# A change to a kernel

A Trainium2 kernel in raw Bass. Each change is traced through the code before it is run; then its result is given, and at the end why.

## The inputs

From the reference program:

~~~python
D_MODEL = 1024
BATCH = 1
SEQ = 512
DEPTH = 1
HEAD_DIM = 64
A_HEADS = 8
A_WIDTH = A_HEADS * HEAD_DIM
DECAY_LORA = 64
ICLR_LORA = 64
GATE_LORA = 160
GN_EPS = 64e-5
B_HEADS = 8
B_WIDTH = B_HEADS * HEAD_DIM
MOBA_BLOCK = 256
MOBA_TOP_K = 3
MOBA_Q_CHUNK = 16
FFN_HIDDEN = ((8 * D_MODEL // 3 + 255) // 256) * 256
RMS_EPS = 1e-6
SHIFT_WIDTH = 3 * A_WIDTH + DECAY_LORA + ICLR_LORA + GATE_LORA
PROJ_WIDTH = SHIFT_WIDTH + 3 * B_WIDTH + 2 * D_MODEL
kernel_name = "hybrid_rwkv7_moba_gated_block"
_drawn_inputs = setup_inputs
def setup_inputs(seed: int = 0) -> dict:
    key = jax.random.key(seed)
    ks = jax.random.split(key, 22)
    L = DEPTH
    f32 = jnp.float32
    def nrm(k, shape, scale):
        return jax.random.normal(k, shape, f32) * scale
    return {
        "x": nrm(ks[0], (BATCH, SEQ, D_MODEL), 1.0),
        "norm_mix_g": 1.0 + nrm(ks[1], (L, D_MODEL), 0.02),
        "w_in": nrm(ks[2], (L, D_MODEL, PROJ_WIDTH), D_MODEL ** -0.5),
        "mu_shift": jax.random.uniform(ks[3], (L, SHIFT_WIDTH), f32),
        "w0": jax.random.uniform(ks[4], (L, A_WIDTH), f32, -6.0, 0.0),
        "w_decay_up": nrm(ks[5], (L, DECAY_LORA, A_WIDTH), 0.5 * DECAY_LORA ** -0.5),
        "a0": nrm(ks[6], (L, A_WIDTH), 0.5),
        "w_iclr_up": nrm(ks[7], (L, ICLR_LORA, A_WIDTH), ICLR_LORA ** -0.5),
        "w_gate_up": nrm(ks[8], (L, GATE_LORA, A_WIDTH), GATE_LORA ** -0.5),
        "k_k": 0.85 + nrm(ks[9], (L, A_WIDTH), 0.05),
        "k_a": 1.0 + nrm(ks[10], (L, A_WIDTH), 0.05),
        "r_k": nrm(ks[11], (L, A_HEADS, HEAD_DIM), 0.1),
        "ln_x_w": 1.0 + nrm(ks[12], (L, A_WIDTH), 0.02),
        "ln_x_b": nrm(ks[13], (L, A_WIDTH), 0.02),
        "w_up_a": nrm(ks[14], (L, A_WIDTH, D_MODEL), A_WIDTH ** -0.5),
        "w_up_b": nrm(ks[15], (L, B_WIDTH, D_MODEL), B_WIDTH ** -0.5),
        "w_o": nrm(ks[16], (L, D_MODEL, D_MODEL), D_MODEL ** -0.5),
        "norm_ffn_g": 1.0 + nrm(ks[17], (L, D_MODEL), 0.02),
        "w_ffn_in": nrm(ks[18], (L, D_MODEL, 2 * FFN_HIDDEN), D_MODEL ** -0.5),
        "w_ffn_out": nrm(ks[19], (L, FFN_HIDDEN, D_MODEL), FFN_HIDDEN ** -0.5),
        "norm_final_g": 1.0 + nrm(ks[20], (D_MODEL,), 0.02),
    }
def setup_inputs(seed=0):
    import zlib
    import numpy as np
    out = dict(_drawn_inputs(seed))
    spreads = {}
    factors = {'norm_mix_g': 3.801,
     'w_decay_up': 7.212,
     'k_k': 27.079,
     'k_a': 3.041,
     'ln_x_w': 61.998,
     'ln_x_b': 59.278,
     'norm_ffn_g': 11.659,
     'norm_final_g': 8.763}
    for name, (base, spread) in spreads.items():
        noise = np.random.default_rng([zlib.crc32(name.encode()), seed]).standard_normal(out[name].shape)
        drawn = base * np.exp(spread * noise) if base else spread * noise
        out[name] = __import__('jax').numpy.asarray(drawn.astype(out[name].dtype))
    for name, factor in factors.items():
        out[name] = (out[name] * factor).astype(out[name].dtype)
    return out
~~~

## The kernel

This version passes the check below. Parts that the changes do not touch are left out, as marked.

~~~python
from contextlib import ExitStack
import concourse.bass as bass
from concourse import mybir
F32 = mybir.dt.float32
F32R = mybir.dt.float32r
U32 = mybir.dt.uint32
ALU = mybir.AluOpType
ACT = mybir.ActivationFunctionType
AX = mybir.AxisListType
P = 128
D = 1024
T = 512
# ... lines 13 to 16 left out
NP_ = AW // P
# ... lines 18 to 39 left out
U_UP = 43
U_WO = 51
U_FI = 59
CLASSIC = 4
TURNS = (FT - CLASSIC) // 3
U_MID = U_FI + 2 * CLASSIC
U_FO = U_MID + 2 * TURNS
N_UNITS = U_FO + FT
TH = T // 2
KH = KD // 2
N_SHIFT = 15
WO_ORDER = [2, 3, 0, 1]
LAST = 3
LAST_DOWN = 4
RKV_TILE = [4, 5, 6, 7, 0, 1, 2, 3, 8, 9, 10, 11]
VB_BANK = [7, 0, 5, 6]
SHIFT_BANK = [0, 5, 4, 5, 4, 5, 6, 7, 4, 5, 0, 1, 4, 5, 4]
FILL_BANK = [7, 3]
ROW = 4 * T
NRAW = 2
NSPL = 4
LEAD = 3
PC = {}
_at = 0
for _n, _k in (("mu", 12), ("mu_wa", 1), ("mu_g", 2), ("w0", 4), ("a0", 4), ("k_k", 4), ("k_a", 4),
               ("r_k", 4), ("ln_w", 4), ("ln_b", 4), ("g_mix", 8)):
    PC[_n] = (_at, _k)
    _at += _k
NPAR = _at
def build(nc, x, norm_mix_g, w_in, mu_shift, w0, w_decay_up, a0, w_iclr_up, w_gate_up, k_k, k_a, r_k,
          ln_x_w, ln_x_b, w_up_a, w_up_b, w_o, norm_ffn_g, w_ffn_in, w_ffn_out, norm_final_g, out):
    xd = x[0].rearrange("(t p) d -> p t d", p=P)
    outd = out[0].rearrange("(t p) d -> p t d", p=P)
    w_in, w_up_a, w_up_b, w_o = w_in[0], w_up_a[0], w_up_b[0], w_o[0]
    w_ffn_in, w_ffn_out = w_ffn_in[0], w_ffn_out[0]
    with ExitStack() as ctx:
        at = [(nc.sbuf_base + 31) // 32 * 32]
        def sb(name, shape, dt=F32):
            t = nc.alloc_sbuf_tensor_at(name, shape, dt, offset=at[0])
            n = 4
            for s in shape[1:]:
                n *= s
            at[0] += (n + 31) // 32 * 32
            assert at[0] <= nc.sbuf_usable_end, (name, at[0])
            return t
        def sem(name):
            return ctx.enter_context(nc.semaphore(name))
        PS = ctx.enter_context(nc.psum_tensor("PS", [P, 8, 512], F32))
        ident = sb("ident", [P, P])
        blk1 = sb("blk1", [P, P])
        par = sb("par", [P, NPAR])
        qk_dram = nc.dram_tensor("qk_scratch", (2 * NP_, P, T), F32).ap()
        m_dram = nc.dram_tensor("m_scratch", (NQ, NP_ * 2 * TT, QB, QB), F32).ap()
        t_dram = nc.dram_tensor("t_scratch", (NQ, NP_ * 2 * TT, QB, QB), F32).ap()
        omka = sb("omka", [P, 4])
        omu = sb("omu", [P, 16])
        ss = sb("ss", [P, 3, TT])
# ... lines 97 to 102 stand in the diff
        wraw = sb("wraw", [P, NRAW, 1024])
        w_hi = sb("w_hi", [P, NSPL, 1024], F32R)
        w_lo = sb("w_lo", [P, NSPL, 1024], F32R)
        base = at[0]
        assert base % ROW == 0
        yaT_hi = sb("yaT_hi", [P, NP_, T], F32R)
        yaT_lo = sb("yaT_lo", [P, NP_, T], F32R)
        mixers = at[0]
        at[0] = base
        lmix = sb("lmix", [P, 3, 512])
        assert at[0] <= mixers
        at[0] = base
        stage = sb("stage", [P, 2, NP_, T])
        at[0] = mixers
        xt = sb("xt", [P, TT, D])
        xn = sb("xn", [P, TT, D])
        junk = sb("junk", [P, D])
        prow = sb("prow", [P, P])
        tmpi = sb("tmpi", [P, P])
        at[0] = mixers
        MT_rb = sb("MT_rb", [P, NH, 2, P])
        LK_rk = sb("LK_rk", [P, NH, 2, P])
        v_at = at[0]
        at[0] = mixers
        rkvT = sb("rkvT", [P, 12, T])
        assert mixers + 8 * T * 4 == v_at
        gate_at = at[0]
        wupg = sb("wupg", [GH, 2, AW])
        gdT = sb("gdT", [GH, 2, T])
        gates_end = at[0]
        at[0] = gate_at
        gT = sb("gT", [P, NP_, T])
        assert at[0] == gates_end
        m_si = sb("m_si", [P, 2, P])
        lora_at = at[0]
        wupda = sb("wupda", [P, AW])
        loraT = sb("loraT", [P, T])
        resets = sb("resets", [P, T])
        at[0] = lora_at
        V_tok = sb("V_tok", [P, AW])
        B_tok_at = at[0]
        B_tok = sb("B_tok", [P, AW])
        K_tok = sb("K_tok", [P, AW])
        kkE_at = at[0]
        kkE_R = sb("kkE_R", [P, NP_, TT, 2, P])
        Bt_at = at[0]
        Bt = sb("Bt", [P, NP_, T])
        Kt = sb("Kt", [P, NP_, T])
        rk = sb("rk", [P, NP_, T])
        x63 = sb("x63", [P, NP_, TT])
        gmid = sb("gmid", [P, NP_, TT])
        gg = sb("gg", [P, NP_, TT])
        ysum = sb("ysum", [P, NH])
        yvar = sb("yvar", [P, NH])
        scratch = at[0]
        at[0] = base
        sq = sb("sq", [P, NP_, T])
        kk = sb("kk", [P, NP_, T])
        at[0] = scratch
        sg = sb("sg", [P, NP_, T])
        X = sb("X", [P, NP_, T])
        at[0] = scratch
        Mfull = sb("Mfull", [P, NP_, 2, TT, P])
        inverse_at = at[0]
        at[0] = scratch
        Tc = sb("Tc", [P, NP_, 2, TT, QB])
        TTc = sb("TTc", [P, NP_, 2, TT, QB])
        U_sb = sb("U_sb", [P, NH, HD])
        TmT = sb("TmT", [P, NH, P])
        S_sb = sb("S_sb", [P, NP_, HD])
        S_tmp = sb("S_tmp", [P, NP_, HD])
        assert at[0] <= inverse_at
# ... lines 175 to 180 stand in the diff
        G_sb = PR[:, 0].rearrange("p h (two d) -> p (h two) d", two=2)
        Tm = sb("Tm", [P, NH, HD])
        yc = sb("yc", [P, NH, HD])
        yT = sb("yT", [P, NP_, P])
        ysq = yT[:].rearrange("p a (b d) -> p (a b) d", d=HD)
        dist = sb("dist", [P, T])
        dtmp = sb("dtmp", [P, T])
        top = (nc.sbuf_usable_end - TT * AW * 4) // 32 * 32
        assert at[0] <= top, (at[0], top)
        at[0] = top
        V_b = sb("V_b", [P, TT, AW])
        at[0] = top
        aT = sb("aT", [P, NP_, T])
        at[0] = mixers
        obT_hi = sb("obT_hi", [P, NP_, T], F32R)
        obT_lo = sb("obT_lo", [P, NP_, T], F32R)
        mixed = at[0]
        PT = sb("PT", [P, 2, TT, P])
        nmax = sb("nmax", [P, 2, 2])
        rsum = sb("rsum", [P, 2, 2])
        rrec = sb("rrec", [P, 2, 2])
        assert at[0] <= gate_at
        at[0] = B_tok_at
        alibi = sb("alibi", [P, 2, T])
        assert at[0] <= kkE_at
        at[0] = kkE_at
        sc = sb("sc", [P, 2, 2, T])
        Pr = sb("Pr", [P, 2, 2, T])
        assert at[0] == Bt_at
        qk_at = at[0]
        qk_raw01 = sb("qk_raw01", [P, 2, 2, T])
        qk_hi01 = sb("qk_hi01", [P, 2, 2, T], F32R)
        at[0] = qk_at
        qk_lo01 = sb("qk_lo01", [P, 2, 2, T], F32R)
        at[0] = mixed
        mixT_hi = sb("mixT_hi", [P, KD, T], F32R)
        mixT_lo = sb("mixT_lo", [P, KD, T], F32R)
        gmul = sb("gmul", [P, 2, 2, T])
        msum = sb("msum", [P, 2, T])
        mix_end = at[0]
        at[0] = base
        hid = sb("hid", [P, FT, T])
        ring_at = at[0]
        hS = sb("hS", [P, 4, 2, KH, TH], F32R)
        pair_a = sb("pair_a", [P, 2, 1024])
        pair_b0 = sb("pair_b0", [P, 1024])
        assert at[0] <= base + 2 * FT * T * 4
        at[0] = ring_at
        hid_hi = sb("hid_hi", [P, NSPL, T], F32R)
        hid_lo = sb("hid_lo", [P, NSPL, T], F32R)
        gfin = sb("gfin", [P, D])
        assert at[0] <= ring_at + 8 * KH * TH * 4
        at[0] = base + 12 * T * 4
        hsum = sb("hsum", [P, 5, KH, TH])
        assert at[0] <= ring_at
        at[0] = base + 2 * FT * T * 4
        x2 = sb("x2", [P, TT, D])
        pair_b1 = sb("pair_b1", [P, 1024])
# ... lines 239 to 245 left out
        vs = sb("vs", [P, TH])
        c21 = sb("c21", [P, TH])
        c11 = sb("c11", [P, TH])
        u4s = sb("u4s", [P, TH])
        wgate = [pair_a[:, 0, :], pair_b0[:]]
        wup = [pair_a[:, 1, :], pair_b1[:]]
        at[0] = mix_end
        gates = sb("gates", [P, KD, 2, T])
        assert at[0] <= top
        qk_at = at[0]
        qk_raw23 = sb("qk_raw23", [P, 2, 2, T])
        qk_hi23 = sb("qk_hi23", [P, 2, 2, T], F32R)
        assert at[0] <= top
        at[0] = qk_at
        qk_lo23 = sb("qk_lo23", [P, 2, 2, T], F32R)
        qk_raw, qk_hi, qk_lo = [[t[:, p] for t in two for p in range(2)]
                                for two in ((qk_raw01, qk_raw23), (qk_hi01, qk_hi23), (qk_lo01, qk_lo23))]
        at[0] = base
        xn2 = sb("xn2", [P, TT, D])
        junk2 = sb("junk2", [P, D])
        gffn = sb("gffn", [P, D])
        at[0] = base
        x3 = sb("x3", [P, TT, D])
        fin = sb("fin", [P, TT, D])
        junk3 = sb("junk3", [P, D])
        xg3 = sb("xg3", [P, D // 2])
        w_loaded = [sem(f"w_loaded{i}") for i in range(NRAW)]
        w_hi_ready = sem("w_hi_ready")
        w_lo_ready = sem("w_lo_ready")
        w_used = sem("w_used")
        prow_zero = sem("prow_zero")
        warm_set = sem("warm_set")
        par_loaded_pool = sem("par_loaded_pool")
        par_loaded_sp = sem("par_loaded_sp")
        x_loaded = [sem(f"x_loaded{i}") for i in range(TT)]
        lora_w_loaded = sem("lora_w_loaded")
        gate_w_loaded = sem("gate_w_loaded")
        consts = sem("consts")
        par_T = sem("par_T")
        par_ready = sem("par_ready")
        omka_ready = sem("omka_ready")
        ss_ready = sem("ss_ready")
        ms_ready = sem("ms_ready")
        std_ready = sem("std_ready")
        rstd_ready = sem("rstd_ready")
        xn_ready = sem("xn_ready")
        xT_ready = sem("xT_ready")
        hhi_ready = sem("hhi_ready")
        hlo_ready = sem("hlo_ready")
        tm_ready = sem("tm_ready")
        mixed_ready = sem("mixed_ready")
        omu_ready = sem("omu_ready")
        r_scaled = sem("r_scaled")
        lora_ready = sem("lora_ready")
        zeros_ready = sem("zeros_ready")
        pool_order = sem("pool_order")
        dve_order = sem("dve_order")
        kkf_sq = sem("kkf_sq")
# ... lines 304 to 310 stand in the diff
        sg_ready = sem("sg_ready")
        a_ready = sem("a_ready")
        X_ready = sem("X_ready")
        gmid_ready = sem("gmid_ready")
        P_ready = sem("P_ready")
        E_ready = sem("E_ready")
        B_ready = sem("B_ready")
        kkE_ready = sem("kkE_ready")
        amix_ready = sem("amix_ready")
        kp_ready = sem("kp_ready")
        Kt_ready = sem("Kt_ready")
        R_ready = sem("R_ready")
        rk_ready = sem("rk_ready")
        gg_ready = sem("gg_ready")
        m_mm = sem("m_mm")
        m_even_ready = sem("m_even_ready")
        m_odd_ready = sem("m_odd_ready")
        m_stored = sem("m_stored")
        m_loaded = sem("m_loaded")
        T_eye = sem("T_eye")
        T_done = sem("T_done")
        t_stored = sem("t_stored")
        t_loaded = sem("t_loaded")
        TTc_ready = sem("TTc_ready")
        T_zeros = sem("T_zeros")
        T_placed = sem("T_placed")
        score_zeros = sem("score_zeros")
        score_mm = sem("score_mm")
        score_ready = sem("score_ready")
        tok_mm = sem("tok_mm")
        tok_ready = sem("tok_ready")
        pr_mm = sem("pr_mm")
        pr_ready = sem("pr_ready")
        zz_mm = sem("zz_mm")
        T_ready = sem("T_ready")
        g_mm = sem("g_mm")
        G_ready = sem("G_ready")
        u_mm = sem("u_mm")
        U_ready = sem("U_ready")
        s_mm = sem("s_mm")
        S_ready = sem("S_ready")
        bonus_mm = sem("bonus_mm")
        bonv_ready = sem("bonv_ready")
        gate_mm = sem("gate_mm")
        gate_ready = sem("gate_ready")
        y_mm = sem("y_mm")
        yc_ready = sem("yc_ready")
        ysq_ready = sem("ysq_ready")
        yvar_ready = sem("yvar_ready")
        ystd_ready = sem("ystd_ready")
        yrstd_ready = sem("yrstd_ready")
        yn_ready = sem("yn_ready")
        yT_mm = sem("yT_mm")
        yT_ready = sem("yT_ready")
        ya_ready = sem("ya_ready")
        yahi_ready = sem("yahi_ready")
        yalo_ready = sem("yalo_ready")
# ... lines 368 to 417 left out
        def pc(name, i=0, n=None):
            o, k = PC[name]
            return par[:, o + i:o + i + (k if n is None else n)]
# ... lines 421 to 426 left out
        param_rows = ((mu_shift[0, 0:1536], "mu", P), (mu_shift[0, C_WD:C_WD + P], "mu_wa", P),
                      (mu_shift[0, C_GD:C_GD + GL], "mu_g", GH), (w0[0], "w0", P), (a0[0], "a0", P),
                      (k_k[0], "k_k", P), (k_a[0], "k_a", P), (r_k[0].rearrange("h d -> (h d)"), "r_k", P),
# ... lines 430 to 592 left out
        def _(pool):
# ... lines 594 to 626 left out
            def keys(p):
                pool.wait_ge(kk_ready, p + 1)
                pool.wait_ge(a_ready, p + 1)
                link(pool.tensor_tensor(Bt[:, p, :], kk[:, p, :], aT[:, p, :], ALU.mult))
                pool.wait_ge(E_ready, p + 1)
                pool.tensor_tensor(Bt[:, p, :], Bt[:, p, :], Kt[:, p, :], ALU.mult).then_inc(B_ready, 1)
            def rows(p):
# ... lines 634 to 639 left out
                pool.tensor_tensor(kkE_R[:, p, :, 1, :], by_chunk(rkvT[:, p, :]), kkE_R[:, p, :, 1, :], ALU.mult)\
                    .then_inc(R_ready, 1)
                pool.wait_ge(amix_ready, p + 1)
                pool.tensor_tensor(rk[:, p, :], aT[:, p, :], rkvT[:, NP_ + p, :], ALU.mult).then_inc(kp_ready, 1)
# ... lines 644 to 652 left out
            for p in range(NP_):
                pool.wait_ge(r_scaled, p + 1)
                pool.tensor_tensor(rk[:, p, :], rk[:, p, :], rkvT[:, p, :], ALU.mult).then_inc(rk_ready, 1)
# ... lines 656 to 689 left out
            def after_y3(c):
# ... lines 691 to 695 left out
                link(pool.tensor_tensor(yT[:], yT[:], rk[:, :, cs], ALU.add))
# ... lines 697 to 719 left out
            with pool.Fori(0, KD // 2) as i:
                for j in range(2):
                    pool.wait_ge(gmul_ready, 2 * i + j + 3)
                    pool.tensor_tensor(msum[:, j, :], gmul[:, j, 0, :], gmul[:, j, 1, :], ALU.add)\
                        .then_inc(msum_ready, 1)
            first, second = slice(0, TH), slice(TH, T)
            def h_raw(dst, kh, cols_):
                ks = slice(KH * kh, KH * kh + KH)
                pool.tensor_tensor(hsum[:, dst], hT_hi[:, ks, cols_].bitcast(F32), hT_lo[:, ks, cols_].bitcast(F32),
                                   ALU.add).then_inc(hsum_ready, 1)
# ... lines 730 to 735 left out
            h_comb(2, 1, 0, 1, ALU.add)
# ... lines 737 to 742 left out
        def _(act):
# ... lines 744 to 751 left out
            def squares(src, junk_, which, t, ready, tile=None):
# ... lines 753 to 756 left out
                act.activation(junk_[:], src[:, tile, :], ACT.Square, accum_out=ss[:, which, t:t + 1])\
                   .then_inc(ss_ready, 1)
            def std(k):
                act.wait_ge(ms_ready, k + 1)
                act.activation(rstd[:, k // TT, k % TT:k % TT + 1], ss[:, k // TT, k % TT:k % TT + 1], ACT.Sqrt)\
                   .then_inc(std_ready, 1)
            act.wait_ge(warm_set, 1)
            act.activation(warm[:, 1:2], warm[:, 0:1], ACT.Sqrt)
            for t in range(TT):
                squares(xt, junk, 0, t, (x_loaded[t], 16))
                if t:
                    std(t - 1)
            std(TT - 1)
            for u in range(2):
                split_hi(u, u)
            def h_hi(which, name):
                for k in range(KD):
                    act.wait_ge(xT_ready, which * KD + k + 1)
                    if which == 0 and k == 0:
                        act.wait_ge(par_ready, 1)
                    act.activation(hT_hi[:, k, :], PS[:, k, :], ACT.Copy, scale=pc(name, k, 1))\
                       .then_inc(hhi_ready, 1)
            h_hi(0, "g_mix")
            split_hi(2, 2)
            def keep_part(u):
                np_ = GH if 0 < u < U_RKV else P
                act.wait_ge(w_used, u + 1)
                if u == 0:
                    act.wait_ge(omu_ready, 1)
                if u < U_RKV:
                    dst, i = lmix[0:np_, u, :], 12 + u
                else:
                    dst, i = rkvT[:, RKV_TILE[u - U_RKV], :], RKV_TILE[u - U_RKV]
                act.activation(dst, PS[0:np_, SHIFT_BANK[u], :], ACT.Copy, scale=omu[0:np_, i:i + 1])\
                   .then_inc(tm_ready, 1)
            def lora_inputs():
                act.wait_ge(mixed_ready, U_LORA + 1)
                act.activation(loraT[0:HD, :], lmix[0:HD, 0, :], ACT.Tanh)
                act.activation(loraT[HD:P, :], lmix[HD:P, 0, :], ACT.Copy).then_inc(lora_ready, 1)
            def gate_inputs():
                act.wait_ge(mixed_ready, U_LORA + 3)
                act.activation(gdT[:], lmix[0:GH, 1:3, :], ACT.Sigmoid).then_inc(lora_ready, 1)
            def sigmoids(p):
                act.wait_ge(z_mm, p + 1)
                act.activation(sg[:, p, :], PS[:, 2 + 4 * (p % 2), :], ACT.Sigmoid, bias=pc("w0", p, 1))\
                   .then_inc(sg_ready, 1)
                act.wait_ge(za_mm, p + 1)
                act.activation(aT[:, p, :], PS[:, 3 + 4 * (p % 2), :], ACT.Sigmoid, bias=pc("a0", p, 1))\
                   .then_inc(a_ready, 1)
            def key_squares(p):
                act.wait_ge(mixed_ready, U_RKV + p + 1)
                act.activation(sq[:, p, :], rkvT[:, NP_ + p, :], ACT.Square, scale=pc("k_k", p, 1)).then_inc(kkf_sq, 1)
            def by_chunk(t):
                return t.rearrange("p (a b) -> p a b", b=P)
            def exps(p):
                if p == 0:
                    act.wait_ge(X_ready, NP_)
                    act.activation(gmid[:], x63[:], ACT.Exp, scale=-CDEC).then_inc(gmid_ready, 1)
                act.wait_ge(P_ready, p + 1)
                act.activation(kkE_R[:, p, :, 1, :], by_chunk(X[:, p, :]), ACT.Exp, scale=-CDEC)
# ... lines 817 to 824 stand in the diff
                    act.wait_ge(omka_ready, 1)
                act.activation(aT[:, p, :], aT[:, p, :], ACT.Identity, bias=omka[:, p:p + 1], scale=pc("k_a", p, 1))\
                   .then_inc(amix_ready, 1)
            def row_scale(p):
                act.wait_ge(R_ready, p + 1)
                act.activation(rkvT[:, p, :], rkvT[:, p, :], ACT.Copy, scale=pc("r_k", p, 1)).then_inc(r_scaled, 1)
            def m_even(p):
                act.wait_ge(m_mm, 2 * p + 1)
                act.activation(Mfull[:, p, 0].rearrange("p c s -> p (c s)"), PS[:, 2 + 4 * (p % 2), :], ACT.Copy)\
                   .then_inc(m_even_ready, 1)
            def tokens(c):
                for i, (dst, bank) in enumerate(((V_tok, 2), (B_tok, 3), (K_tok, 0))[0:3 if c < TT - 1 else 1]):
                    act.wait_ge(tok_mm, 3 * c + i + 1)
                    if c and i == 0:
                        act.wait_ge(s_mm, c)
                        act.wait_ge(y_mm, c)
                    act.activation(dst[:], PS[:, bank, :], ACT.Copy).then_inc(tok_ready, 1)
            def join_32(c, half):
                lo, hi = slice(HD * half, HD * half + QB), slice(HD * half + QB, HD * half + HD)
                act.wait_ge(zz_mm, 4 * c + half + 1)
                act.wait_ge(T_placed, c + 1)
                if half == 0:
                    act.activation(Tm[hi, :, lo], PS[hi, 6, 0:256].rearrange("p (h c) -> p h c", c=QB), ACT.Copy)
                act.activation(TmT[lo, :, hi], PS[lo, 6 + half, 256:512].rearrange("p (h c) -> p h c", c=QB),
                               ACT.Copy).then_inc(T_ready, 1)
            def join_64(c, half):
                act.wait_ge(zz_mm, 4 * c + 2 + half + 1)
                act.activation(TmT[0:HD, 4 * half:4 * half + 4, HD:P],
                               PS[0:HD, 6 + half, 0:256].rearrange("p (h d) -> p h d", d=HD), ACT.Copy)\
                   .then_inc(T_ready, 1)
            def minus_u(c):
                for half in range(2):
                    act.wait_ge(u_mm, 2 * c + half + 1)
                    if c:
                        act.wait_ge(s_mm, c)
                        act.wait_ge(y_mm, c)
                    act.activation(U_sb[:, 4 * half:4 * half + 4, :],
                                   PS[:, 6 + half, 0:256].rearrange("p (h d) -> p h d", d=HD), ACT.Copy,
                                   scale=-1.0).then_inc(U_ready, 1)
            def gate_out(p):
                if p == 0:
                    act.wait_ge(gate_mm, 1)
                act.activation(gT[:, p, :], PS[:, 1 + p, :], ACT.Copy).then_inc(gate_ready, 1)
            def ystd(c):
                act.wait_ge(yvar_ready, c + 1)
                act.activation(yvar[:], yvar[:], ACT.Sqrt).then_inc(ystd_ready, 1)
            def y_affine(c):
                act.wait_ge(yT_mm, c + 1)
                if c:
                    act.wait_ge(yalo_ready, c)
                for p in range(NP_):
                    ins = act.activation(yT[:, p, :], cols(1, "p (a b) -> p a b", b=P)[:, p, :], ACT.Identity,
                                         bias=pc("ln_b", p, 1), scale=pc("ln_w", p, 1))
                ins.then_inc(yT_ready, 1)
            def ya_hi(c):
                act.wait_ge(ya_ready, c + 1)
                if c == TT - 1:
                    for i in range(2):
                        act.wait_ge(qk_stored[i], 16 * NP_)
                act.activation(yaT_hi[:, :, c * P:(c + 1) * P], yT[:], ACT.Copy).then_inc(yahi_ready, 1)
            for u in range(N_SHIFT):
                if u == N_SHIFT - 2:
                    keep_part(u)
                split_hi(u + LEAD, u + LEAD)
                if u == 2:
                    lora_inputs()
                if u == 4:
                    gate_inputs()
                if 4 <= u < 8:
# ... lines 894 to 906 stand in the diff
                    for p in range(u - 10, u - 8):
                        a_mix(p)
                if u != N_SHIFT - 2:
                    keep_part(u)
                if u >= 13:
                    for p in range(2 * (u - 13), 2 * (u - 13) + 2):
                        row_scale(p)
                if u in (3, 4):
                    sigmoids(2 * (u - 3))
                    sigmoids(2 * (u - 3) + 1)
            for j in range(4):
                split_hi(U_VB + j + LEAD, U_VB + j + LEAD)
                if j == 1:
                    for p in range(NP_):
                        gate_out(p)
            act.wait_ge(kp_ready, NP_)
            for t in range(TT):
                if t < TT - 1:
                    act.wait_ge(vb_mm, t + 1)
                else:
                    act.wait_ge(w_used, U_VB + 4)
                act.activation(V_b[:, t, :], PS[:, VB_BANK[t], :], ACT.Copy).then_inc(vb_ready, 1)
            def fill_out(n):
                act.wait_ge(w_used, U_QK + n + 1)
                if n >= 2:
                    act.wait_ge(qk_stored[n % 2], 16 * (n // 2))
                act.activation(stage[:, n % 2, :, T - P:T], cols(FILL_BANK[n % 2], "p (a b) -> p a b", b=P), ACT.Copy,
                               scale=1.0 if n % 2 else -HD ** -0.5).then_inc(fill_ready, 1)
            def pair_hi(p):
                act.wait_ge(qk_loaded[p], 16)
                act.activation(qk_hi[p], qk_raw[p], ACT.Copy).then_inc(qkhi_ready, 1)
            for c in range(TT):
                split_hi(U_QK + 2 * c + LEAD, U_QK + 2 * c + LEAD)
                fill_out(2 * c)
                tokens(c)
                if c:
                    y_affine(c - 1)
                join_32(c, 0)
                join_32(c, 1)
                join_64(c, 0)
                join_64(c, 1)
                if c:
                    ya_hi(c - 1)
                minus_u(c)
                if c + 1 < TT:
                    split_hi(U_QK + 2 * c + 1 + LEAD, U_QK + 2 * c + 1 + LEAD)
                else:
                    pair_hi(0)
                fill_out(2 * c + 1)
                if c + 1 < TT:
                    ystd(c)
            act.activation(warm[:, 1:2], warm[:, 0:1], ACT.Exp)
            split_hi(U_GATE + LEAD - 1, U_GATE + LEAD - 1)
            def probs(m):
                n = P * (m % TT + 1)
                for e in range(2):
                    act.wait_ge(sc_ready, 2 * m + e + 1)
                    if m >= 2:
                        act.wait_ge(pT_mm, 2 * (m - 2) + e + 1)
                        act.wait_ge(rrec_ready, m - 1)
                    act.activation(Pr[:, m % 2, e, 0:n], sc[:, m % 2, e, 0:n], ACT.Exp, bias=nmax[:, m % 2, e:e + 1],
                                   scale=-1.0, accum_out=rsum[:, m % 2, e:e + 1]).then_inc(exp_ready, 1)
# ... lines 969 to 1009 left out
            act.activation(warm[:, 2:3], warm[:, 0:1], ACT.Sqrt)
# ... lines 1011 to 1125 left out
            act.activation(warm[:, 3:4], warm[:, 0:1], ACT.Sqrt)
# ... lines 1127 to 1129 left out
            t = WO_ORDER[-1]
            for h in range(2):
                hc = slice(h * D // 2, (h + 1) * D // 2)
                act.wait_ge(x3_ready, TT + h)
                act.activation(junk3[:, hc], x3[:, t, hc], ACT.Square, accum_out=last_ss[:, h:h + 1])\
                   .then_inc(ss_ready, 1)
            std(3 * TT - 1)
            act.wait_ge(rstd_ready, 3 * TT)
            act.wait_ge(gx_ready, 1)
            act.activation(fin[:, t, D // 2:D], xg3[:], ACT.Copy, scale=rstd[:, 2, TT - 1:TT]).then_inc(fin_last, 1)
            act.wait_ge(fin_last, 1)
            act.dma_start(outd[:, t, D // 2:D], fin[:, t, D // 2:D]).then_inc(out_done, 16)
        @block.vector
        def _(dve):
            n = [0]
            def link(ins):
                n[0] += 1
                ins.then_inc(dve_order, 1)
                dve.wait_ge(dve_order, n[0])
            def split_lo(u, fourth):
                s, q = fourth % NRAW, fourth % NSPL
                dve.wait_ge(w_hi_ready, u + 1)
                n = unit_width(u)
                dve.tensor_tensor(w_lo[:, q, 0:n], wraw[:, s, 0:n], w_hi[:, q, 0:n].bitcast(F32), ALU.subtract)\
                   .then_inc(w_lo_ready, 1)
            def mean_square(which, t):
                k = which * TT + t
                dve.wait_ge(ss_ready, k + 1)
                s = ss[:, which, t:t + 1]
                dve.tensor_scalar(s, s, 1.0 / D, RMS_EPS, ALU.mult, ALU.add).then_inc(ms_ready, 1)
            def norm(src, dst, which, t, tile=None):
                tile = t if tile is None else tile
                k = which * TT + t
                dve.wait_ge(std_ready, k + 1)
                r = rstd[:, which, t:t + 1]
                dve.reciprocal(r, r).then_inc(rstd_ready, 1)
                dve.wait_ge(rstd_ready, k + 1)
                if dst is not None:
                    dve.tensor_scalar(dst[:, tile, :], src[:, tile, :], r, None, ALU.mult).then_inc(xn_ready, 1)
            def h_lo(which, name):
                for k in range(KD):
                    dve.wait_ge(hhi_ready, which * KD + k + 1)
                    dve.scalar_tensor_tensor(out=hT_lo[:, k, :], in0=PS[:, k, :], scalar=pc(name, k, 1),
                                             in1=hT_hi[:, k, :].bitcast(F32), op0=ALU.mult, op1=ALU.subtract)\
                       .then_inc(hlo_ready, 1)
            for t in range(TT):
                mean_square(0, t)
                if t:
                    norm(xt, xn, 0, t - 1)
            norm(xt, xn, 0, TT - 1)
            split_lo(0, 0)
            dve.wait_ge(par_T, 1)
            dve.tensor_copy(par[:], PS[:, 7, T - P:T - P + NPAR]).then_inc(par_ready, 1)
            dve.wait_ge(par_ready, 1)
            dve.tensor_scalar(omka[:], pc("k_a"), -1.0, 1.0, ALU.mult, ALU.add).then_inc(omka_ready, 1)
            dve.tensor_scalar(omu[:, 0:12], pc("mu"), -1.0, 1.0, ALU.mult, ALU.add)
            dve.tensor_scalar(omu[:, 12:15], par[:, PC["mu_wa"][0]:PC["mu_wa"][0] + 3], -1.0, 1.0, ALU.mult, ALU.add)\
               .then_inc(omu_ready, 1)
# ... lines 1188 to 1193 stand in the diff
                    dst, mu = lmix[:, 0, :], pc("mu_wa")
                elif u < U_RKV:
                    np_ = GH
                    dst, mu = lmix[0:GH, u, :], par[0:GH, PC["mu_g"][0] + u - 1:PC["mu_g"][0] + u]
                else:
                    tile = RKV_TILE[u - U_RKV]
                    dst, mu = rkvT[:, tile, :], pc("mu", tile, 1)
                dve.wait_ge(tm_ready, u + 1)
                dve.scalar_tensor_tensor(out=dst[:, 1:T], in0=PS[0:np_, SHIFT_BANK[u], 0:T - 1], scalar=mu,
                                         in1=dst[:, 1:T], op0=ALU.mult, op1=ALU.add).then_inc(mixed_ready, 1)
            def decay_sums(p):
                dve.wait_ge(sg_ready, p + 1)
                if p == 0:
                    dve.wait_ge(zeros_ready, 1)
                link(dve.tensor_tensor_scan(X[:, p, :], resets[:], sg[:, p, :], 0.0, ALU.mult, ALU.add))
                dve.tensor_copy(x63[:, p, :], X[:, p, :].rearrange("p (a b) -> p a b", b=P)[:, :, HD - 1])\
                   .then_inc(X_ready, 1)
            def key_norm(p):
# ... lines 1212 to 1222 stand in the diff
                e = kkE_R[:, p, :, 0, :]
                dve.tensor_tensor(e, kk[:, p, :].rearrange("p (a b) -> p a b", b=P), e, ALU.mult).then_inc(kkE_ready, 1)
            def m_odd(p):
                dve.wait_ge(m_mm, 2 * p + 2)
                if p == 0:
                    dve.wait_ge(E_ready, NP_)
                dve.tensor_copy(Mfull[:, p, 1].rearrange("p c s -> p (c s)"), PS[:, 3 + 4 * (p % 2), :])\
                   .then_inc(m_odd_ready, 1)
            def eliminate(j):
                n, w = QB - 1 - j, j + 1
                o = outer[:, 0:n * w].rearrange("b (i c) -> b i c", c=w)
                link(dve.tensor_tensor(o, Mb[:, j + 1:QB, j:j + 1].to_broadcast([P, n, w]),
                                       Tb[:, j:j + 1, 0:w].to_broadcast([P, n, w]), ALU.mult))
                ins = dve.tensor_tensor(Tb[:, j + 1:QB, 0:w], Tb[:, j + 1:QB, 0:w], o, ALU.subtract)
                if j < QB - 2:
                    link(ins)
                else:
                    ins.then_inc(T_done, 1)
            def transposed():
                dve.wait_ge(t_loaded, 16 * NQ)
                dve.transpose(TTc[:].rearrange("p a b c j -> p (a b c j)"), Tc[:].rearrange("p a b c j -> p (a b c j)"))\
                   .then_inc(TTc_ready, 1)
            def scores(c):
                if c == 0:
                    dve.wait_ge(score_zeros, 1)
                for q in range(8):
                    dve.wait_ge(score_mm, 8 * c + q + 1)
                    if c and q == 0:
                        dve.wait_ge(y_mm, c)
                    h = 4 * (q % 2) + 2 * (q % 4 // 2)
                    dst = (MT_rb if q < 4 else LK_rk)[:, h:h + 2]
                    mask = m_si[:].unsqueeze(1).to_broadcast([P, 2, 2, P])
                    src = cols(q % 4, "p (h k t) -> p h k t", h=2, k=2)
                    dve.copy_predicated(out=dst, mask=mask.bitcast(U32), data=src).then_inc(score_ready, 1)
            def minus_32(c, half):
                r = slice(HD * half + QB, HD * half + HD)
                dve.wait_ge(pr_mm, 4 * c + half + 1)
                dve.tensor_scalar(PR[r].rearrange("p a h c -> p (a h) c")[:, :, 0:QB],
                                  PS[r, 4 + half, 0:256].rearrange("p (h c) -> p h c", c=QB), -1.0, None,
                                  ALU.mult).then_inc(pr_ready, 1)
            def minus_64(c, half):
                dve.wait_ge(pr_mm, 4 * c + 2 + half + 1)
                dve.tensor_scalar(PR[HD:P, half, :, 0:HD],
                                  PS[HD:P, 4 + half, 0:256].rearrange("p (h d) -> p h d", d=HD), -1.0, None, ALU.mult)\
                   .then_inc(pr_ready, 1)
            def state_g(c):
                for half in range(2):
                    dve.wait_ge(g_mm, 2 * c + half + 1)
                    dve.tensor_copy(G_sb[:, 4 * half:4 * half + 4, :],
                                    PS[:, 4 + half, 0:256].rearrange("p (h d) -> p h d", d=HD)).then_inc(G_ready, 1)
            def bonus(p):
                dve.wait_ge(bonus_mm, p + 1)
                dve.tensor_tensor(rk[:, p, :], PS[:, 1 + p, :], rkvT[:, 8 + p, :], ALU.mult).then_inc(bonv_ready, 1)
            def state(c):
                src = PS[:, 0, 0:256].rearrange("p (a d) -> p a d", d=HD)
                dve.wait_ge(s_mm, c + 1)
                dve.wait_ge(gg_ready, NP_)
                if c:
                    link(dve.tensor_tensor(S_tmp[:], src, S_sb[:], ALU.add))
# ... lines 1282 to 1285 left out
            def y_centre(c):
                y = PS[:, 4:6, 0:256]
                dve.wait_ge(y_mm, c + 1)
                link(dve.tensor_reduce(ysum[:].rearrange("p (a b) -> p a b", a=2),
                                       y.rearrange("p a (b d) -> p a b d", d=HD), AX.X, ALU.add))
                if c:
                    dve.wait_ge(yT_mm, c)
                dve.scalar_tensor_tensor(out=yc[:].rearrange("p (a b) d -> p a b d", a=2),
                                         in0=wide(ysum[:], HD).rearrange("p (a b) d -> p a b d", a=2),
                                         scalar=-1.0 / HD, in1=y.rearrange("p a (b d) -> p a b d", d=HD),
                                         op0=ALU.mult, op1=ALU.add).then_inc(yc_ready, 1)
            def y_var(c):
                dve.wait_ge(ysq_ready, c + 1)
                link(dve.tensor_reduce(yvar[:], ysq, AX.X, ALU.add))
                dve.tensor_scalar(yvar[:], yvar[:], 1.0 / HD, GN_EPS, ALU.mult, ALU.add).then_inc(yvar_ready, 1)
            def y_rstd(c):
                dve.wait_ge(ystd_ready, c + 1)
                dve.reciprocal(yvar[:], yvar[:]).then_inc(yrstd_ready, 1)
# ... lines 1304 to 1376 left out
            def score_bias(m):
                w = P * (m % TT + 1)
                for e in range(2):
# ... lines 1380 to 1383 left out
                    dve.tensor_tensor_reduce(sc[:, m % 2, e, 0:w], PS[:, 2 + 2 * (m % 2) + e, 0:w],
                                             alibi[:, e, T - w:T], 1.0, 3e38, ALU.add, ALU.min,
                                             nmax[:, m % 2, e:e + 1]).then_inc(sc_ready, 1)
            def weights(m):
                n = P * (m % TT + 1)
                dve.wait_ge(exp_ready, 2 * m + 2)
                dve.reciprocal(rrec[:, m % 2, :], rsum[:, m % 2, :]).then_inc(rrec_ready, 1)
# ... lines 1391 to 1439 left out
            def tile_add(t):
# ... lines 1441 to 1444 left out
                dve.tensor_tensor(x2[:, t, :].rearrange("p (a b) -> p a b", a=2),
                                  x2[:, t, :].rearrange("p (a b) -> p a b", a=2), PS[:, 2 * t:2 * t + 2, :],
                                  ALU.add).then_inc(x2_ready, 1)
# ... lines 1448 to 1524 left out
            def seven_dve(it, b, last=False):
# ... lines 1526 to 1534 left out
                dve.tensor_tensor(u2s[:], p1s[:], p64, ALU.add).then_inc(out_sum, 1)
# ... lines 1536 to 1538 left out
                dve.tensor_tensor(c11[:], p1s[:], p2, ALU.add).then_inc(out_sum, 1)
                dve.wait_ge(out_sum, 9 * s + 1)
                dve.wait_ge(prod7_mm, 7 * s + 12)
                dve.tensor_tensor(vs[:], u2s[:], p17, ALU.add).then_inc(out_sum, 1)
# ... lines 1543 to 1550 left out
                dve.tensor_tensor(u4s[:], u2s[:], p5s[:], ALU.add).then_inc(out_sum, 1)
# ... lines 1552 to 1554 left out
                dve.tensor_tensor(up[:, TH:T], vs[:], p5s[:], ALU.add).then_inc(out_sum, 1)
                dve.wait_ge(out_sum, 9 * s + 5)
                dve.wait_ge(prod7_mm, 7 * s + 14)
                dve.tensor_tensor(up[:, 0:TH], u4s[:], p53, ALU.add).then_inc(out_sum, 1)
# ... lines 1559 to 1601 left out
            for n, t in enumerate(WO_ORDER[:-1]):
                dve.wait_ge(z_mm_out, n + 1)
                dve.tensor_tensor(x3[:, t, :].rearrange("p (a b) -> p a b", a=2),
                                  x2[:, t, :].rearrange("p (a b) -> p a b", a=2), PS[:, 2 * t:2 * t + 2, :],
                                  ALU.add).then_inc(x3_ready, 1)
# ... lines 1607 to 1610 left out
            def last_sum(h):
                dve.wait_ge(z_mm_out, TT + h)
                dve.tensor_tensor(x3[:, t, half[h]], x2[:, t, half[h]], PS[:, 2 * t + h, :], ALU.add)\
# ... lines 1614 to 1617 left out
            dve.tensor_scalar(s, last_ss[:, 0:1], 1.0 / D, RMS_EPS, ALU.mult, ALU.add).then_inc(half_ms, 1)
# ... lines 1619 to 1622 left out
            dve.scalar_tensor_tensor(out=s, in0=last_ss[:, 1:2], scalar=1.0 / D, in1=s, op0=ALU.mult, op1=ALU.add)\
# ... lines 1624 to 1628 left out
        def _(pe):
# ... lines 1630 to 1675 left out
            def key_norm(p):
                pe.wait_ge(kkf_sq, p + 1)
                if p >= 2:
                    pe.wait_ge(nrm2_ready, p - 1)
                pe.matmul(PS[:, p % 2, :], blk1[:], sq[:, p, :], start=True, stop=True).then_inc(nrm2_mm, 1)
# ... lines 1681 to 1727 left out
            def tokens(c):
                cs = slice(c * P, (c + 1) * P)
                for i, (bank, sd) in enumerate(((2, 7), (3, 8), (0, 5))[0:3 if c < TT - 1 else 1]):
                    pe.wait_ge(score_ready, 8 * c + sd)
                    for p in range(NP_):
                        src = (rkvT[:, 8 + p, cs], Bt[:, p, cs], Kt[:, p, cs])[i]
# ... lines 1734 to 1872 left out
            for u in range(N_SHIFT):
# ... lines 1874 to 1877 left out
                elif u in (10, 11):
                    pe.wait_ge(nrm2_ready, u - 7)
# ... lines 1880 to 2161 left out
_INS = ["x", "norm_mix_g", "w_in", "mu_shift", "w0", "w_decay_up", "a0", "w_iclr_up", "w_gate_up", "k_k", "k_a",
# ... lines 2163 to 2178 left out
~~~

## The check

Each version is built for the chip and then run in the instruction-level simulator with its race detector on. The run must end, and the outputs must be finite and agree with the reference within bounds. A version can fail by a data race, a semaphore race, a deadlock, NaN or inf, wrong values, a read of memory that it has not written, or a refusal by the build. The simulator fills memory that was never written with NaN and refuses most reads of bytes that still belong to an earlier tile.

## Change 1, to the kernel above

~~~diff
--- before.py
+++ after.py
@@ -97,6 +97,7 @@
         rstd = sb("rstd", [P, 3, TT])
         last_ss = sb("last_ss", [P, 2])
         warm = sb("warm", [P, 4])
+        half_kk = sb("half_kk", [P, 4])
         at[0] = (at[0] + ROW - 1) // ROW * ROW
         hT_hi = sb("hT_hi", [P, KD, T], F32R)
         hT_lo = sb("hT_lo", [P, KD, T], F32R)
@@ -175,6 +176,9 @@
         at[0] = inverse_at
         Mb = sb("Mb", [P, QB, QB])
         Tb = sb("Tb", [P, QB, QB])
+        outer_at = at[0]
+        rsq2 = sb("rsq2", [P, 2, T])
+        at[0] = outer_at
         outer = sb("outer", [P, QB * QB])
         at[0] = inverse_at
         PR = sb("PR", [P, 2, 4, P])
@@ -304,7 +308,8 @@
         nrm2_mm = sem("nrm2_mm")
         nrm2_ready = sem("nrm2_ready")
         nrm_ready = sem("nrm_ready")
-        rinv_ready = sem("rinv_ready")
+        half_kk_ready = sem("half_kk_ready")
+        key_step = sem("key_step")
         kk_ready = sem("kk_ready")
         z_mm = sem("z_mm")
         za_mm = sem("za_mm")
@@ -817,8 +822,17 @@
                 act.activation(Kt[:, p, :], X[:, p, :], ACT.Exp, scale=CDEC)
                 act.activation(kkE_R[:, p, :, 0, :], by_chunk(sg[:, p, :]), ACT.Exp, scale=-CDEC).then_inc(E_ready, 1)
             def norms(p):
-                act.wait_ge(nrm2_ready, p + 1)
-                act.activation(sq[:, p, :], sq[:, p, :], ACT.Sqrt).then_inc(nrm_ready, 1)
+                for i in range(2):
+                    act.wait_ge(nrm2_ready, p + i + 1)
+                    act.activation(kk[:, p + i, :], sq[:, p + i, :], ACT.Ln).then_inc(nrm_ready, 1)
+                for i in range(2):
+                    act.wait_ge(nrm_ready, 3 * p + i + 1)
+                    act.activation(kk[:, p + i, :], kk[:, p + i, :], ACT.Exp, scale=-0.5).then_inc(nrm_ready, 1)
+                for i in range(2):
+                    act.wait_ge(nrm_ready, 3 * p + i + 3)
+                    if p:
+                        act.wait_ge(key_step, 2 * i + 1)
+                    act.activation(rsq2[:, i, :], kk[:, p + i, :], ACT.Square).then_inc(nrm_ready, 1)
             def a_mix(p):
                 act.wait_ge(B_ready, p + 1)
                 if p == 0:
@@ -894,13 +908,11 @@
                     key_squares(u - 4)
                 if u == 6:
                     norms(0)
-                    norms(1)
                 if u == 7:
                     for p in range(NP_):
                         exps(p)
                 if u == 8:
                     norms(2)
-                    norms(3)
                 if u in (10, 12):
                     for p in range(u - 10, u - 8):
                         m_even(p)
@@ -1188,6 +1200,7 @@
             h_lo(0, "g_mix")
             split_lo(1, 1)
             split_lo(2, 2)
+            dve.tensor_scalar(half_kk[:], pc("k_k"), -0.5, None, ALU.mult).then_inc(half_kk_ready, 1)
             def shift(u):
                 np_ = P
                 if u == U_LORA:
@@ -1212,11 +1225,14 @@
                 dve.wait_ge(nrm2_mm, p + 1)
                 dve.tensor_scalar(sq[:, p, :], PS[:, p % 2, :], 1e-24, None, ALU.max).then_inc(nrm2_ready, 1)
             def key_unit(p):
-                dve.wait_ge(nrm_ready, p + 1)
-                dve.reciprocal(sq[:, p, :], sq[:, p, :]).then_inc(rinv_ready, 1)
-                dve.wait_ge(rinv_ready, p + 1)
-                dve.scalar_tensor_tensor(out=kk[:, p, :], in0=rkvT[:, NP_ + p, :], scalar=pc("k_k", p, 1),
-                                         in1=sq[:, p, :], op0=ALU.mult, op1=ALU.mult).then_inc(kk_ready, 1)
+                dve.wait_ge(nrm_ready, 6 * (p // 2) + 5 + p % 2)
+                dve.tensor_tensor(sq[:, p, :], sq[:, p, :], rsq2[:, p % 2, :], ALU.mult).then_inc(key_step, 1)
+                dve.wait_ge(half_kk_ready, 1)
+                dve.scalar_tensor_tensor(out=kk[:, p, :], in0=rkvT[:, NP_ + p, :], scalar=half_kk[:, p:p + 1],
+                                         in1=kk[:, p, :], op0=ALU.mult, op1=ALU.mult).then_inc(key_step, 1)
+                dve.wait_ge(key_step, 2 * p + 2)
+                dve.scalar_tensor_tensor(out=kk[:, p, :], in0=sq[:, p, :], scalar=-3.0, in1=kk[:, p, :],
+                                         op0=ALU.add, op1=ALU.mult).then_inc(kk_ready, 1)
             def key_rows(p):
                 dve.wait_ge(kk_ready, p + 1)
                 dve.wait_ge(E_ready, p + 1)
~~~

### Trace

1. The diff, hunk by hunk.
- `half_kk` [P,4] is added after `warm`, before the rounding to `ROW`.
- `rsq2` [P,2,T] is placed at `outer_at`, and `outer` starts at the same address.
- Semaphore `rinv_ready` goes; `half_kk_ready` and `key_step` come.
- `norms(p)` becomes a pair routine on ScalarE: Ln from `sq` to `kk`, Exp in place on `kk`, Square from `kk` to `rsq2`. Each of the six increments `nrm_ready`.
- The calls become `norms(0)` at u == 6 and `norms(2)` at u == 8.
- VectorE computes `half_kk` from `pc("k_k")`.
- `key_unit(p)` becomes three VectorE instructions on `sq`, `rsq2` and `kk`, with `key_step` twice and `kk_ready` once.

2. Space at the front. ident 512, blk1 512, par 51 words as 224, omka 32, omu 64, ss 64, rstd 64, last_ss 32 and warm 32 make 1536 bytes. `half_kk` adds 32, giving 1568. `ROW` = 4 * 512 = 2048, so the rounding absorbs the 32 bytes unless the base offset leaves a remainder in a narrow 32-byte window. `sbuf_base` is not printed. Growth is otherwise zero.

3. Extent of `rsq2`. Its size is 2 * 512 * 4 = 4096 bytes. With QB = 32, `outer` is 1024 * 4 = 4096 as well. `Mb` and `Tb` take 8192, so `rsq2` covers inverse_at + 8192 to + 12288. The chain PR 4096, Tm 2048, yc 2048, yT 2048, dist 2048, dtmp 2048 reaches + 14336 under `assert at[0] <= top`. So `rsq2` stays below `aT`, which is live at `top`.

4. Does `rsq2` lie over something live in the shift phase? `sg` and `X` take 8192 each from `scratch`, ending at scratch + 16384, which is also where `Mfull` ends and `inverse_at` begins. `xt`, `xn`, `junk`, `prow` and `tmpi` cover about 37 KiB from `mixers`. `inverse_at` lies far above that, past rkvT (24 KiB), kkE_R (16 KiB), Bt, Kt and rk. The shared bytes belong to `outer`, `yT` and `dist`. `outer` is written by `eliminate`, whose `Mb` data descends from kkE of all pairs, hence from `kk_ready` after every read of `rsq2`. `yT` comes after the scan's outputs. The writer of `dist` is left out; its bytes are also those of `outer`.

5. `nrm_ready` by hand. `norms(0)`: Ln gives 1, 2; Exp waits for 1, 2 and gives 3, 4; Square waits 3 * 0 + i + 3 = 3, 4 and gives 5, 6. `norms(2)`: Ln gives 7, 8; Exp waits 6 + i + 1 = 7, 8 and gives 9, 10; Square waits 9, 10 and gives 11, 12. `key_unit` waits 6 * (p // 2) + 5 + p % 2 = 5, 6, 11, 12. Each value names the Square for that p. All increments come from one strict-FIFO engine.

6. `key_step` by hand. p = 0 gives 1, 2; p = 1 gives 3, 4; p = 2 gives 5, 6; p = 3 gives 7, 8. The third instruction waits 2p + 2 = 2, 4, 6, 8, covering both the new `sq` and the new `kk`. On reuse of `rsq2`, `norms(2)` waits `2 * i + 1` = 1, 3: exactly the multiplies of p = 0 and p = 1 that read slots 0 and 1. The overwrite is ordered.

7. Hazards on `sq` and `kk`. Could VectorE overwrite `sq[:, p]` while Ln still reads it? Ln completed before Exp could start, since Exp waits on its increment; Square waits on Exp, and VectorE waits on Square. The in-place rewrite of `kk[:, p]` also follows Square, its last ScalarE reader. Ln's input waits for `nrm2_ready` p + i + 1 = 1, 2, then 3, 4. Pool's `keys` and VectorE's `key_rows` wait `kk_ready` p + 1, still one increment per p.

8. Is an earlier write to the `kk` bytes now a danger? `kk` is at base + 8192, while `lmix` ends at base + 6144. Only `sq` overlaps `lmix`, as before. `stage` covers the same bytes; the printed stores in `fill_out` come in the later QK loop, behind work that depends on the keys.

9. `half_kk`. Its source `par` is waited for with `dve.wait_ge(par_ready, 1)`, and the wait on `half_kk_ready` covers the same-engine scalar read. The Trainium skill's Vector engine page says a [P,1] statistic read by the next instruction with no semaphore is stale; here a wait is present.

10. Arithmetic. With y = exp(-0.5 ln s), the code forms (s y² − 3) * (k * (−0.5 k_k) * y) = k k_k y (1.5 − 0.5 s y²), a Newton step for the reciprocal root. At the clamp s = 1e-24, y = 1e12 and y² = 1e24, finite in fp32. At large s nothing is extreme. The step squares a relative error of 1e-5 down to rounding. The sign is right.

11. Legality. All operands of the new instructions are SBUF fp32. Ln, Exp and Square are ScalarE functions. The skill's ScalarE page warns that a function absent from the active set gives garbage, but says the back end places loads, and that one set holds exp and ln. No PSUM access is added.

12. Can the new wait close a cycle? At u = 8 ScalarE needs `key_step` 3 before `keep_part(8)`, so VectorE must reach `key_unit(1)` before `shift(8)`, which waits `tm_ready` 9. The VectorE call order is left out. `key_unit(1)` needs only `norms(0)` at u = 6, and VectorE must already reach `key_norm(3)` before `shift(8)` for `nrm2_ready` 4. `m_even(0)` at u = 10 further requires the first keys by then. The printed lines permit an acyclic order but do not prove it.

13. Removal of `rinv_ready`. Both printed uses went together; the value it ordered is gone. The old order of `norms(1)` at u = 6 and `norms(3)` at u = 8 is kept by the pair form.

14. Weighing. No printed line shows a fault. The riskiest access is the second Square into `rsq2`, closed by `act.wait_ge(key_step, 2 * i + 1)`; the remaining doubt is whether that wait deadlocks against the unseen VectorE order. The version is expected to pass.

Verdict before the run: it passes the check (chance of passing: 83 in 100).

### Result

The version passed the check. It also gave the right result on a Trainium2 chip.

## Why change 1 passed

A near version failed with a data race:

~~~text
RaceCondition: Single-core race (core 0)
WRITE(half_kk_106) without proper synchronization with prior op WRITE(Tb_108) which is Pool instruction #23, but this WRITE is only synchronized with Pool instructions through #19.
Prior Instruction I-733 :  PL Memset wait:S[pool_order]>=7 out=[dt.float32@Tb_108_set:[[1024, 128], [1, 1024]]] mode=Const constant=0  update:S[pool_order]++1
[cut]
~~~

From that version to this one:

~~~diff
--- before.py
+++ after.py
@@ -98,4 +98,5 @@
         last_ss = sb("last_ss", [P, 2])
         warm = sb("warm", [P, 4])
+        half_kk = sb("half_kk", [P, 4])
         at[0] = (at[0] + ROW - 1) // ROW * ROW
         hT_hi = sb("hT_hi", [P, KD, T], F32R)
@@ -174,9 +175,9 @@
         assert at[0] <= inverse_at
         at[0] = inverse_at
-        rsq2 = sb("rsq2", [P, 2, T])
-        half_kk = sb("half_kk", [P, NP_])
-        at[0] = inverse_at
         Mb = sb("Mb", [P, QB, QB])
         Tb = sb("Tb", [P, QB, QB])
+        outer_at = at[0]
+        rsq2 = sb("rsq2", [P, 2, T])
+        at[0] = outer_at
         outer = sb("outer", [P, QB * QB])
         at[0] = inverse_at
~~~

The easy place to break is the borrowed memory. `Mb` and `Tb` are each 32 * 32 * 4 = 4096 bytes from `inverse_at`. In the near version `rsq2` (2 * 512 * 4 = 4096 bytes) lay exactly on `Mb`, so `half_kk` began where `Tb` begins.

The message names that pair: the Pool Memset I-733 clears all 1024 words of `Tb`, and the write of `half_kk` is ordered only after Pool instruction #19, not #23. On VectorE that write now follows `split_lo(2, 2)`, and no printed wait there concerns `Tb`.

The rule comes from the message: two writes to shared bytes by two different engines need a semaphore path between them, whatever their tensor names.

In this version `half_kk` follows `warm` in space of its own. `outer_at = at[0]` after `Tb` puts `rsq2` at + 8192 to + 12288, clear of both `Mb` and `Tb`. It shares bytes with `outer`, which `eliminate` writes on VectorE, the engine that reads `rsq2`, and only after the matrices built from the finished keys.

Inside the new chain, `act.wait_ge(key_step, 2 * i + 1)` waits for 1 and 3, the reads of both slots by pairs 0 and 1, before ScalarE refills them. A version without that wait was not run.

The trace in hindsight. The forecast was right. Steps 2 to 4 decided it: they put `half_kk` in its own space and `rsq2` above `Mb` and `Tb`. They did not mention Pool's early clearing of `Tb`, the danger the near run shows, and step 14 ranked the slot reuse as riskiest instead. Step 4 is false where it says that the shared bytes belong to `outer`, `yT` and `dist`: counted from `base`, `rsq2` takes 122112 to 126208 and `qk_hi23` takes 118784 to 126976, so `qk_hi23` covers it too. This did no harm, since the run reported no race there. Step 12 rested on the left-out VectorE call order, and step 4 on the left-out writer of `dist`; step 2 lacked `sbuf_base`. The result settles these for this build: no deadlock, no race over those bytes and no space failure. The correct chip run agrees.

To carry over. When a new buffer borrows the address of later-phase buffers, add up byte offsets and look for early initialising writes to those buffers, such as a Pool memset, not only for their main use. A small constant written early is safer in space that nothing else shares.
